# A change to a kernel

A Trainium2 kernel in raw Bass. Each change is traced through the code before it is run; then its result is given, and at the end why.

## The inputs

From the reference program:

~~~python
D_MODEL = 1024
BATCH = 1
SEQ = 512
DEPTH = 1
PLE_DIM = 256
HEAD_DIM = 64
FOX_HEADS = 8
SB_HEADS = 8
FOX_WIDTH = FOX_HEADS * HEAD_DIM
SB_WIDTH = SB_HEADS * HEAD_DIM
D_FF = 2816
Q_BLOCK = 128
EPS = 1e-6
FORGET_BIAS_INIT = 2.0
IN_SIZES = (FOX_WIDTH, FOX_WIDTH, FOX_WIDTH, FOX_HEADS, SB_WIDTH, SB_WIDTH, SB_WIDTH, D_MODEL, D_MODEL)
IN_WIDTH = 3 * FOX_WIDTH + FOX_HEADS + 3 * SB_WIDTH + 2 * D_MODEL
HY_WIDTH = 512
HY_ORDER = 2
SHORT_CONV = 3
FILTER_EMB = 33
FILTER_HIDDEN = 64
DECAY_TARGET = 1e-2
FAST_DECAY = 0.3
SLOW_DECAY = 1.5
MIN_DECAY = math.log(DECAY_TARGET) / SLOW_DECAY
MAX_DECAY = math.log(DECAY_TARGET) / FAST_DECAY
MLA_HEADS = 8
QK_NOPE = 64
QK_ROPE = 32
QK_DIM = QK_NOPE + QK_ROPE
V_DIM = 64
Q_LORA = 384
KV_LORA = 256
ATTN_WIDTH = MLA_HEADS * V_DIM
ROPE_THETA = 10000.0
IN_COLS = 4 * HY_WIDTH + Q_LORA + KV_LORA + QK_ROPE + ATTN_WIDTH + 2 * D_MODEL
_drawn_inputs = setup_inputs
def setup_inputs(seed=0):
    out = dict(first_inputs(seed))
    for name, value in second_inputs(seed + 1).items():
        if name != "x":
            out[name + "_2"] = value
    return out
def setup_inputs(seed=0):
    import zlib
    import numpy as np
    out = dict(_drawn_inputs(seed))
    spreads = {}
    factors = {'ffn1_norm': 2.677,
     'forget_bias': 33.728,
     'q_norm': 7.198,
     'k_norm': 7.061,
     'ffn2_norm': 3.365,
     'ple_norm': 26.434,
     'g_norm_2': 8.0,
     'b_gate_2': 21.549,
     'b_short_2': 8.0,
     'b_f1_2': 8.0,
     'freq_1_2': 8.0,
     'b_f2_2': 8.0,
     'freq_2_2': 8.0,
     'hy_bias_2': 3.904,
     'g_cq_2': 64.0,
     'w_uq_2': 2.817,
     'g_ckv_2': 64.0,
     'g_qn_2': 64.0,
     'g_kn_2': 64.0}
    for name, (base, spread) in spreads.items():
        noise = np.random.default_rng([zlib.crc32(name.encode()), seed]).standard_normal(out[name].shape)
        drawn = base * np.exp(spread * noise) if base else spread * noise
        out[name] = __import__('jax').numpy.asarray(drawn.astype(out[name].dtype))
    for name, factor in factors.items():
        out[name] = (out[name] * factor).astype(out[name].dtype)
    return out
~~~

## The kernel

This version passes the check below. Parts that the changes do not touch are left out, as marked.

~~~python
from contextlib import ExitStack
import math
import numpy as np
import concourse.bass as bass
from concourse import mybir
F32 = mybir.dt.float32
F32R = mybir.dt.float32r
ACT = mybir.ActivationFunctionType
ALU = mybir.AluOpType
AXX = mybir.AxisListType.X
P = 128
D = 1024
T = 512
DT = D // P
# ... lines 15 to 39 left out
BASE, RUNS = {}, []
# ... lines 41 to 43 left out
    BASE[_name] = _u
# ... lines 45 to 64 left out
def build(nc, wk, wd, wp, wq, x_in, p_in, vec_in, constf_in, constr_in, rope_in, decay_in, pos_in,
          wf1_in, wf2_in, wf3_in, hyb_in, out, hidden_dram, spec_dram, x_dram):
    ctx = ExitStack()
    def sem(name):
        return ctx.enter_context(nc.semaphore(name))
    with ctx:
        def keep(name, shape, dt=F32):
            return ctx.enter_context(nc.sbuf_tensor(name, shape, dt))
        h_hi = keep("h_hi", [P, DT, T], F32R)
        h_lo = keep("h_lo", [P, DT, T], F32R)
# ... lines 75 to 78 left out
        xT = keep("xT", [P, DT, T])
# ... lines 80 to 88 left out
        ident, block_ones, ones, before = (constf[:, i, :] for i in range(4))
        ident_r, neg_tri, neg_ones, mask_qk, mask_kq = (constr[:, i, :] for i in range(5))
        head_sq = [square, sumsq]
        def at(kib, name, shape, dt=F32):
            return nc.alloc_sbuf_tensor_at(name, shape, dt, offset=arena0 + int(kib * 1024))
        mid_hi = at(0, "mid_hi", [P, FH, T], F32R)
        mid_lo = at(22, "mid_lo", [P, FH, T], F32R)
        sig = at(44, "sig", [P, T])
# ... lines 97 to 126 left out
        gate = [at(64 + 4 * i, f"gate{i}", [P, 2, T]) for i in range(2)]
        gated = at(72, "gated", [P, 2, T])
        sum32 = at(76, "sum32", [P, T])
        p32 = at(52, "p32", [P, 2, T])
# ... lines 131 to 137 stand in the diff
        cq_lo = at(38, "cq_lo", [P, 3, T], F32R)
        ckv_hi = at(44, "ckv_hi", [P, 2, T], F32R)
        ckv_lo = at(48, "ckv_lo", [P, 2, T], F32R)
        mprob = [at(54 + 8 * i, f"mprob{i}", [P, TT, T]) for i in range(2)]
# ... lines 142 to 149 left out
        lat_sq = [square, sumsq, *(at(86 + 2 * i, f"lat_sq{i}", [P, T]) for i in range(3))]
        lat_factor = [rstd, at(102, "lat_factor", [P, T])]
# ... lines 152 to 173 left out
        def bank(b, n=512):
            return psum[:, 512 * b:512 * b + n]
        def col(name, i=0, p=P):
            return vec[0:p, VEC[name] + i:VEC[name] + i + 1]
        landed = [sem(f"landed{s}") for s in range(2)]
        hi_ready = sem("hi_ready")
        lo_ready = sem("lo_ready")
        unit_done = sem("unit_done")
# ... lines 182 to 214 left out
        next_hi = [0]
        def split_hi(act, u, k=0):
            s, w = u % 2, WIDTH[class_of[u]]
            act.wait_ge(landed[s], 16 * (u // 2 + 1) + k * 8)
            if not (isinstance(k, int) and u < 3):
                act.wait_ge(unit_done, u - 1 + k)
            act.activation(whi[s][:, 0:w], raw[s][:, 0:w], ACT.Copy).then_inc(hi_ready, 1)
        def split_hi_to(act, u):
            while next_hi[0] < min(u, UNITS):
                split_hi(act, next_hi[0])
                next_hi[0] += 1
# ... lines 226 to 241 left out
        def linear(pe, dst, u, m_hi, m_lo, n, first=0, chunk_ready=None, ready_base=0, signal=True):
            for c, (a, b) in enumerate(weight_chunks(u, first, n)):
                if chunk_ready is not None:
                    pe.wait_ge(chunk_ready, ready_base + c + 1)
                last = products(pe, dst, [(a, b, m_hi[:, c, :], m_lo[:, c, :])], start=c == 0, stop=c == n - 1)
            if signal:
                last.then_inc(unit_done, 1)
            return last
        def linear_by_token(pe, banks, u, j, of, s_hi, s_lo, chunk_ready=None, bank_ready={}, first=0, signal=True):
# ... lines 251 to 267 left out
        x_updated = sem("x_updated")
        squared = sem("squared")
        summed = sem("summed")
        counts = {"x": 2, "sq": 0, "sum": 0}
        def clear_sum(dve):
            dve.memset(sumsq[:, :], 0.0).then_inc(summed, 1)
            counts["sum"] += 1
        def add_square(dve, x, k=0, i=0):
            dve.wait_ge(summed, counts["sum"] + k)
            dve.tensor_tensor(square[:, :], x, x, ALU.mult).then_inc(squared, 1)
            counts["sq"] += 1
            dve.wait_ge(squared, counts["sq"] + k)
            dve.tensor_tensor(sumsq[:, :], sumsq[:, :], square[:, :], ALU.add).then_inc(summed, 1)
            counts["sum"] += 1
        gained_hi = sem("gained_hi")
        gained = sem("gained")
        counts["gain"] = 0
        def split_gained(dve, x, gain, o, k=0):
            fixed = isinstance(k, int)
            hi, lo = ((h[:, o, :] if fixed else h[:, bass.ds(o + k, 1), :].rearrange("p a t -> p (a t)"))
                      for h in (h_hi, h_lo))
            g = col(gain, o) if fixed else vec[:, bass.ds(VEC[gain] + o + k, 1)]
            dve.tensor_scalar(hi, x, g, None, ALU.mult).then_inc(gained_hi, 1)
            counts["gain"] += 1
            dve.wait_ge(gained_hi, counts["gain"] + k)
            dve.scalar_tensor_tensor(lo, x, g, hi.bitcast(F32), ALU.mult, ALU.subtract).then_inc(gained, 1)
        class Norm:
            signals = [sem(f"norm_{s}") for s in ("mean", "std", "rstd", "f32", "hi", "ready")]
            norms, tiles = 0, 0
            def __init__(self, x, n, gain, hi, lo, total, factor_at=rstd, stages=stage32):
                self.x, self.n, self.gain, self.hi, self.lo, self.total = x, n, gain, hi, lo, total
                self.factor_at, self.stages = factor_at, stages
                self.mean, self.std, self.rstd, self.f32, self.hi_made, self.ready = Norm.signals
                self.i, self.base = Norm.norms, Norm.tiles
                Norm.norms, Norm.tiles = Norm.norms + 1, Norm.tiles + n
            def tensor(self, pe):
                if self.i == 0:
# ... lines 305 to 319 stand in the diff
                    if splits and k in splits:
                        split_hi_to(act, splits[k])
            def vector(self, dve):
                dve.wait_ge(self.rstd, self.i + 1)
                for k in range(self.n + 1):
                    if k < self.n:
                        if k > 1:
                            dve.wait_ge(self.ready, self.base + k - 1)
                        dve.scalar_tensor_tensor(self.stages[k % 2], self.x[:, k, :], col(self.gain, k),
                                                 self.factor_at, ALU.mult, ALU.mult).then_inc(self.f32, 1)
                    if k:
                        dve.wait_ge(self.hi_made, self.base + k)
                        dve.tensor_tensor(self.lo[:, k - 1, :], self.stages[(k - 1) % 2],
                                          self.hi[:, k - 1, :].bitcast(F32), ALU.subtract).then_inc(self.ready, 1)
        class LateNorm(Norm):
            def __init__(self, x, n, gain, total, gained_base):
                Norm.__init__(self, x, 0, gain, h_hi, h_lo, total)
                self.n, self.base = n, gained_base
                self.ready = gained
        def update_x(dve, unit, o, k, b, scale, squares, gain):
            dve.wait_ge(unit_done, unit + 1 + k)
            x = xT[:, o, :] if isinstance(k, int) else xT[:, bass.ds(o + k, 1), :].rearrange("p a t -> p (a t)")
            dve.scalar_tensor_tensor(x, bank(b), scale, x, ALU.mult, ALU.add).then_inc(x_updated, 1)
            counts["x"] += 1
            if squares:
                dve.wait_ge(x_updated, counts["x"] + k)
# ... lines 346 to 348 left out
        def update_loop(dve, base, banks, scale, squares, gain=None):
            if squares:
                clear_sum(dve)
            dve.wait_ge(x_updated, counts["x"])
            c0 = dict(counts)
# ... lines 354 to 364 left out
        SUMS = {"ffn1": 9, "mix": 18, "ffn2": 27, "ple": 36, "block2": 45}
        XS = {"ffn1_0": 2, "out1": 18, "ffn2_0": 26, "ple": 42, "out2": 50}
        class FeedForward:
            signals = [sem(f"ffn_{s}") for s in ("gate", "sigmoid", "silu", "scaled", "mid", "mid_hi", "mid_ready")]
# ... lines 369 to 392 left out
            def tensor(self, pe):
                for half in range(2):
                    up, down, f0 = BASE[f"{self.name}_up{half}"], BASE[f"{self.name}_down{half}"], self.first + half * FH
                    def hidden_tile(f):
# ... lines 397 to 402 left out
                        linear(pe, bank(apart), up + 2 * f, h_hi, h_lo, DT, chunk_ready=self.norm.ready if apart else None,
                               ready_base=self.norm.base)
# ... lines 405 to 416 left out
                    def down_tile(b, k, first=False):
                        pe.wait_ge(lo_ready, down + b + 1 + k)
                        pe.wait_ge(x_updated, self.x_base + 8 * half + b - 1 + k)
                        linear(pe, bank(2 + b % 2), down + b, mid_hi, mid_lo, FH,
                               chunk_ready=self.ready if first else None, ready_base=f0)
# ... lines 422 to 425 left out
                    if half == 0 and self.order == 0:
                        filters.tensor_layer(pe, 1)
                    for b in range(2, DT):
                        down_tile(b, 0)
                        if half == 0 and b < 6:
                            filters.tensor_tile(pe, self.order, 2 * b - 4)
                            filters.tensor_tile(pe, self.order, 2 * b - 3)
                    if half == 0:
                        filters.tensor_unit(pe, self.order, 0)
            def scalar(self, act):
                for half in range(2):
                    up, f0 = BASE[f"{self.name}_up{half}"], self.first + half * FH
                    def sigmoid(f, k=0):
                        act.wait_ge(self.gate, f0 + f + 1 + k)
                        if f0 + f:
                            act.wait_ge(self.silu, f0 + f + k)
                        act.activation(sig[:, :], gate32[:, :], ACT.Sigmoid).then_inc(self.sig, 1)
                    if half == 0:
                        split_hi_to(act, up + 5)
                        self.norm.factor(act)
                        act.preload_act_table(ACT.Sigmoid)
                        sigmoid(0)
                        sigmoid(1)
                        split_hi_to(act, up + 6)
# ... lines 450 to 455 stand in the diff
                        split_hi_to(act, up + 4)
                    f = 1 if half else 2
                    with act.Fori(0, FH - 1 - f) as i:
                        split_hi(act, up + 2 * f + 2, i * 2)
                        sigmoid(f, i)
                        split_hi(act, up + 2 * f + 3, i * 2)
                    next_hi[0] = up + 2 * FH
                    split_hi_to(act, up + 2 * FH + 1)
                    sigmoid(FH - 1)
                    split_hi_to(act, up + 2 * FH + 2)
                    if half == 0:
                        filters.scalar_tiles(act, self.order, up + 2 * FH)
                        if self.order:
                            ple.load(act)
                        act.preload_act_table(ACT.Sigmoid)
                    split_hi_to(act, up + 2 * FH + DT)
            def vector(self, dve):
                dve.wait_ge(self.norm.rstd, self.norm.i + 1)
                for half in range(2):
                    up, f0 = BASE[f"{self.name}_up{half}"], self.first + half * FH
                    def hidden_tile(f, i, b):
                        u, n = up + 2 * f, f0 + f + 1 + i
                        dve.wait_ge(unit_done, u + 1 + i * 2)
                        dve.tensor_tensor(gate32[:, :], bank(b), rstd[:, :], ALU.mult).then_inc(self.gate, 1)
                        dve.wait_ge(self.sig, n)
                        dve.wait_ge(self.gate, n)
                        dve.tensor_tensor(silu[:, :], sig[:, :], gate32[:, :], ALU.mult).then_inc(self.silu, 1)
                        dve.wait_ge(self.silu, n)
                        dve.tensor_tensor(silu[:, :], silu[:, :], rstd[:, :], ALU.mult).then_inc(self.scaled, 1)
# ... lines 485 to 487 left out
                        hi, lo = ((m[:, f, :] if isinstance(i, int) else
                                   m[:, bass.ds(i + f, 1), :].rearrange("p a t -> p (a t)")) for m in (mid_hi, mid_lo))
                        dve.wait_ge(self.mid, n)
                        dve.tensor_copy(hi, mid32[:, :]).then_inc(self.mid_hi, 1)
                        dve.wait_ge(self.mid_hi, n)
                        dve.tensor_tensor(lo, mid32[:, :], hi.bitcast(F32), ALU.subtract).then_inc(self.ready, 1)
                        dve.wait_ge(self.ready, n)
# ... lines 495 to 500 stand in the diff
                    if half == 0:
                        dve.wait_ge(x_updated, counts["x"])
                        for b in range(DT):
                            update_x(dve, BASE[f"{self.name}_down0"] + b, b, 0, 2 + b % 2, 0.5, False, None)
                            if self.order == 0 and b < 2:
                                filters.vector_layer(dve, b)
                            if 2 <= b < 6:
                                filters.vector_tiles(dve, self.order, (2 * b - 4, 2 * b - 3))
                    else:
                        update_loop(dve, BASE[f"{self.name}_down1"], (2, 3), 0.5, True, self.next_gain)
        norm_ffn1 = LateNorm(xT, DT, "ffn1_norm", SUMS["ffn1"], 0)
        ffn1 = FeedForward(1, norm_ffn1, XS["ffn1_0"], None)
        norm_mix = Norm(xT, DT, "mix_norm", h_hi, h_lo, SUMS["mix"], bank(7), [bank(4), bank(5)])
        main = (slice(0, HD), slice(HD, P))
        other = (slice(HD, P), slice(0, HD))
        class FoxAttention:
            def __init__(self):
                (self.scores, self.maxed, self.neg, self.exped, self.inv, self.normed, self.turned, self.copied0,
                 self.copied1, self.summed, self.out_hi, self.out) = (
                    sem(f"fox_{x}") for x in ("scores", "maximum", "negated", "exped", "inverse", "normed",
# ... lines 521 to 591 left out
            def scalar(self, act):
                for t in range(TT):
                    self.scalar_exp(act, 0, t)
                split_hi_to(act, BASE["gate1"] + 3)
                for h in range(HEADS):
                    self.scalar_outputs(act, h)
                    split_hi_to(act, BASE["gate1"] + h + 4)
# ... lines 599 to 629 left out
            def vector(self, dve):
                self.vector_maximum(dve, 0)
                for h in range(HEADS):
                    total, inverse = self.cols(h, 1), self.cols(h, 2)
                    dve.wait_ge(self.exped, TT * (h + 1))
                    dve.reciprocal(inverse, total).then_inc(self.inv, 1)
                    dve.wait_ge(self.inv, h + 1)
                    for t in range(TT):
                        row = self.prob[h % 2][:, t, 0:(t + 1) * P]
                        dve.tensor_scalar(row, row, inverse[:, t:t + 1], None, ALU.mult).then_inc(self.normed, 1)
                    merge1.vector_gate(dve, h)
                    if h:
                        self.vector_outputs(dve, h - 1)
                    if h + 1 < HEADS:
                        self.vector_maximum(dve, h + 1)
                self.vector_outputs(dve, HEADS - 1)
# ... lines 646 to 651 left out
        class FoxProjections:
# ... lines 653 to 655 left out
                    sem(f"fox_{x}") for x in ("square", "head_sum", "std", "rstd", "f32", "hi", "qk_ready", "constants",
                                              "forget", "softplus", "v"))
            def unit(self, j):
                return BASE["fox_q"] + j if j < 2 else BASE["fox_k"] + j - 2
            def tensor(self, pe, norm):
                for j in range(9):
# ... lines 662 to 666 left out
                    if j < 8:
# ... lines 668 to 673 left out
                        linear(pe, bank(j % 4), u, h_hi, h_lo, DT, chunk_ready=norm.ready if j == 0 else None,
                               ready_base=norm.base)
# ... lines 676 to 813 left out
                self.hi, self.ready, self.v = (sem(f"stick_{x}") for x in ("hi", "qk_ready", "v"))
# ... lines 815 to 820 left out
            def tensor(self, pe):
                for j in range(2, 8):
                    self.tensor_unit(pe, j)
                for j in range(4):
                    pe.wait_ge(fox.out, HEADS)
                    pe.wait_ge(lo_ready, BASE["sb_v"] + j + 1)
                    linear_by_token(pe, (4, 5, 6, 7), BASE["sb_v"] + j, j, 4, h_hi, h_lo,
                                    bank_ready={7: (merge1.seven_read, 9)} if j == 0 else {})
                    if j == 0:
                        pe.wait_ge(self.ready, 24)
                        stick.tensor_z(pe, 0)
# ... lines 832 to 857 left out
            def vector(self, dve):
                for j in range(4):
                    for e in range(2):
                        dve.wait_ge(self.hi, 4 * j + 2 * e + 2)
                        dve.scalar_tensor_tensor(sq_lo[main[e], 2 * j + e, :], bank(j)[main[e], :], HD ** -0.5,
                                                 sq_hi[main[e], 2 * j + e, :].bitcast(F32), ALU.mult,
                                                 ALU.subtract).then_inc(self.ready, 1)
                    dve.wait_ge(self.ready, 4 * j + 2)
                    for e in range(2):
                        dve.tensor_copy(sq_lo[other[e], 2 * j + e, :],
                                        sq_lo[main[e], 2 * j + e, :].bitcast(F32)).then_inc(self.ready, 1)
                for j in range(4):
                    for e in range(2):
                        h = 2 * j + e
                        dve.wait_ge(self.hi, 17 + h)
                        dve.tensor_tensor(sk_both[other[e], h, :], bank(j)[main[e], :],
                                          sk_both[main[e], h, :].bitcast(F32), ALU.subtract).then_inc(self.ready, 1)
# ... lines 875 to 916 left out
            def tensor(self, pe):
                self.tensor_sums(pe, 0)
                pe.wait_ge(stickp.v, 2)
                self.tensor_z(pe, 1)
                merge1.tensor_part(pe, 0, 7)
                merge1.tensor_part(pe, 1, 6)
                for h in range(1, HEADS):
                    if h + 1 < HEADS:
                        self.tensor_z(pe, h + 1)
                    if h == 1:
                        merge1.tensor_part(pe, 2, 7)
                        merge1.tensor_part(pe, 3, 6)
                    elif h < 6:
                        merge1.tensor_part(pe, h + 2, 7)
                    else:
                        merge1.tensor_first_gate(pe, DT // 2 * (h - 6))
                    self.tensor_sums(pe, h)
                    self.tensor_outputs(pe, h - 1)
                self.tensor_outputs(pe, HEADS - 1)
# ... lines 936 to 956 left out
            def scalar(self, act):
                self.scalar_weight(act, 0)
                for h in range(1, HEADS):
                    self.scalar_softplus(act, h)
                    if h >= 2:
                        self.scalar_weight(act, h - 1)
                        self.scalar_output(act, h - 2)
                    if h in (1, 2, 4, 6):
                        split_hi_to(act, BASE["part1"] + {1: 3, 2: 4, 4: 5, 6: 6}[h])
                self.scalar_weight(act, HEADS - 1)
                self.scalar_output(act, HEADS - 2)
                split_hi_to(act, BASE["merge1"] + 3)
                self.scalar_output(act, HEADS - 1)
# ... lines 970 to 1006 left out
        class SplitMerge:
            signals = [sem(f"merge_{x}") for x in ("gate", "part", "sum", "hi", "ready", "half")]
# ... lines 1009 to 1014 left out
            def tensor(self, pe):
# ... lines 1016 to 1033 left out
                for b in range(DT):
# ... lines 1035 to 1039 left out
                    linear(pe, bank(b % 2), self.out_base + b, merged_hi, merged_lo, DT,
                           chunk_ready=self.ready if b == 0 else None, ready_base=self.sums)
            def scalar(self, act):
                for p in range(4):
                    for g in range(2):
                        b = 2 * p + g
                        act.wait_ge(unit_done, self.base + 3 * p + g + 1)
                        if p >= 2:
                            act.wait_ge(self.part, self.parts + DT + b - 3)
                        act.activation(gate[p % 2][:, g, :], bank(self.gate_bank(p, g)), ACT.Sigmoid,
                                       **self.bias(2 * b + 1)).then_inc(self.gate, 1)
                        split_hi_to(act, self.base + 3 * p + g + 3)
                    if p:
                        self.load(act, p - 1)
                    split_hi_to(act, self.base + 3 * p + 5)
                self.load(act, 3)
                split_hi_to(act, self.out_base + DT)
# ... lines 1057 to 1085 left out
        class FirstMerge(SplitMerge):
# ... lines 1087 to 1091 left out
            def gate_bank(self, p, g):
# ... lines 1093 to 1107 left out
            def tensor_part(self, pe, b, at_bank):
                u, g = BASE["part1"] + b // 2, b % 2
                if g == 0:
                    pe.wait_ge(lo_ready, u + 1)
# ... lines 1112 to 1122 left out
            def vector_part(self, dve, b, at_bank):
                dve.wait_ge(*((unit_done, BASE["part1"] + b // 2 + 1) if b % 2 else (self.half, b // 2 + 1)))
                dve.wait_ge(self.gate, b + 1)
                dve.tensor_tensor(xT[:, b, :], xT[:, b, :], bank(at_bank), ALU.mult).then_inc(self.part, 1)
            def tensor_first_gate(self, pe, first):
                if first == 0:
                    pe.wait_ge(lo_ready, self.base + 1)
                    pe.wait_ge(self.part, DT)
                linear_piece(pe, bank(7), self.base, h_hi, h_lo, first, DT // 2, DT)
            def wait_gate_banks(self, pe, p):
                pe.wait_ge(stick.weight, HEADS - 1 + p)
            def wait_other(self, pe, p):
                pe.wait_ge(stick.out, HEADS)
                if p:
                    pe.wait_ge(self.gate, self.gates + DT + 1)
            def vector(self, dve):
                self.vector_merge(dve)
                self.vector_update(dve, True, "ffn2_norm")
        merge1 = FirstMerge()
        norm_ffn2 = LateNorm(xT, DT, "ffn2_norm", SUMS["ffn2"], DT)
        ffn2 = FeedForward(2, norm_ffn2, XS["ffn2_0"], "ple_norm")
# ... lines 1144 to 1206 stand in the diff
        class LatentAttention:
            def __init__(self):
                (self.rope_landed, self.square, self.total, self.factor, self.f32, self.hi, self.lo, self.turn,
                 self.z_sig, self.z, self.v) = (
                    sem(f"latent_{x}") for x in ("rope_landed", "square", "total", "factor", "f32", "hi", "lo",
                                                 "key_turn", "z_sigmoid", "z", "v"))
                (self.q32, self.k32, self.k_rot, self.q_hi, self.q_lo, self.k_hi, self.k_lo, self.sq, self.sum,
                 self.q_factor, self.k_factor) = (
                    sem(f"mla_{x}") for x in ("q32", "k32", "k_rotated", "q_hi", "q_lo", "k_hi", "k_lo", "squares",
                                              "sums", "q_factor", "k_factor"))
                (self.scores, self.neg, self.exped, self.normed, self.turned, self.copied0,
                 self.copied1, self.out, self.y, self.y_hi, self.ready) = (
                    sem(f"mla_{x}") for x in ("scores", "negated", "exped", "normed", "transposed",
# ... lines 1220 to 1230 left out
            def tensor_latents(self, pe):
                u = BASE["mla_cq"]
                for j in range(6):
                    pe.wait_ge(lo_ready, u + j + 1)
                    if j:
                        pe.wait_ge(filters.spec, 14 if j == 1 else 16)
                    linear(pe, bank(j), u + j, h_hi, h_lo, DT, chunk_ready=norm_block2.ready if j == 0 else None,
                           ready_base=norm_block2.base)
                    if j == 3:
                        for c in range(3):
                            pe.wait_ge(self.square, c + 1)
# ... lines 1242 to 1377 left out
            def scalar_square(self, act, j):
                act.wait_ge(unit_done, BASE["mla_cq"] + j + 1)
                if j < 5:
                    act.activation(lat_sq[j][:, :], bank(j), ACT.Square).then_inc(self.square, 1)
                else:
                    act.wait_ge(self.turn, 3)
                    act.activation(sq_k[HD:QKD, :], bank(5)[HD:QKD, :], ACT.Square).then_inc(self.square, 1)
            def scalar_factor(self, act, i):
                act.wait_ge(self.total, i + 1)
                act.activation(std[:, :], bank(7 - i), ACT.Ln, scale=1.0 / ((3, 2)[i] * P),
                               bias=col("eps")).then_inc(self.factor, 1)
                act.wait_ge(self.factor, 2 * i + 1)
                act.activation(lat_factor[i][:, :], std[:, :], ACT.Exp, scale=-0.5).then_inc(self.factor, 1)
            def split_place(self, j, parts):
                return (parts[0][:, j, :] if j < 3 else parts[1][:, j - 3, :])
            def scalar_latent(self, act, j):
                act.wait_ge(self.f32, j + 1)
                act.activation(self.split_place(j, (cq_hi, ckv_hi)), stage32[j % 2][:, :], ACT.Copy).then_inc(self.hi, 1)
# ... lines 1396 to 1401 stand in the diff
                for j in range(1, 4):
                    split_hi_to(act, u + j + 2)
                    self.scalar_square(act, j)
# ... lines 1405 to 1416 left out
                act.preload_act_table(ACT.Sigmoid)
# ... lines 1418 to 1420 left out
            def scalar_z(self, act, j):
                act.wait_ge(unit_done, self.unit_z(j) + 1)
                act.activation(zs[:, j, :], bank(j), ACT.Sigmoid).then_inc(self.z_sig, 1)
            def scalar_key_square(self, act, h):
                act.wait_ge(unit_done, self.unit(h) + 1)
                if h:
                    act.wait_ge(self.sum, 2 * h - 1)
                act.activation(sq_k[0:HD, :], bank(1)[0:HD, :], ACT.Square).then_inc(self.sq, 1)
            def scalar_query_square(self, act, h):
                act.wait_ge(unit_done, self.unit(h) + 1)
                if h:
                    act.wait_ge(self.sum, 2 * h)
                act.activation(sq_q[0:QKD, :], bank(0)[0:QKD, :], ACT.Square).then_inc(self.sq, 1)
            def scalar_key_factor(self, act, h):
                act.wait_ge(self.sum, 2 * h + 1)
                act.activation(std[:, :], bank(2), ACT.Ln, scale=1.0 / QKD, bias=col("eps")).then_inc(self.k_factor, 1)
# ... lines 1437 to 1684 left out
        class Filters:
# ... lines 1686 to 1690 left out
                    sem(f"filter_{x}") for x in ("landed", "layer", "argument", "turn", "sine", "hidden_stored", "tile",
                                                 "f32", "bias", "hi", "ready", "even", "spectrum", "stored", "loaded"))
            def unit(self, o, m):
                return BASE[f"spectra{o}"] if m == 0 else BASE[f"spectra{o}_rest"] + m - 1
            def load(self, act, o):
                if o == 0:
                    act.dma_start(posT[:, :], pos_in).then_inc(self.landed, 16)
                    act.dma_start(wf1[:, :], wf1_in).then_inc(self.landed, 16)
                    act.dma_start(wf2[:, :], wf2_in).then_inc(self.landed, 16)
                else:
                    act.wait_ge(self.hid_stored, 16)
                    act.dma_start(hid[1][:, :], hidden_dram).then_inc(self.landed, 16)
                act.dma_start(wf3[:, :], wf3_in[:, 2 * o * T:2 * (o + 1) * T]).then_inc(self.landed, 16)
                act.dma_start(decay[:, :, :], decay_in).then_inc(self.landed, 16)
                act.dma_start(hyb[:, :], hyb_in[:, o, :]).then_inc(self.landed, 16)
# ... lines 1706 to 1711 left out
            def tensor_layer(self, pe, i):
                if i == 0:
                    pe.wait_ge(self.landed, self.LANDED[0])
# ... lines 1715 to 1718 left out
            def tensor_tile(self, pe, o, i):
# ... lines 1720 to 1722 left out
                elif i == 0:
                    pe.wait_ge(self.landed, self.LANDED[1])
                if i >= 2:
                    pe.wait_ge(self.f32, n - 1)
                side, t = self.TILES[i]
                pe.matmul(bank(4 + n % 2), hid[1][:, t * P:(t + 1) * P], wf3[:, side * T:(side + 1) * T],
                          start=True, stop=True).then_inc(self.tile, 1)
# ... lines 1730 to 1735 stand in the diff
                    for c, (w_hi, w_lo) in enumerate(weight_chunks(u, 4 * odd, 4)):
                        i = 4 * odd + c
                        if m == 0:
# ... lines 1739 to 1845 left out
            def tensor(self, pe):
                for i in range(8):
                    if i + 3 < 8:
                        self.tensor_unit(pe, i + 3)
                    elif i == 5:
                        pe.wait_ge(mla.copied0, 2 * HEADS)
                        merge2.tensor_gate(pe, 0, 6)
                    pe.wait_ge(self.conv, i + 1)
                    if i >= 2:
                        pe.wait_ge(*((self.ready, i - 1) if i < 6 else (self.copied, i - 5)))
                    for t in range(TT):
                        last = pe.transpose(psum[:, 512 * (4 + i % 2) + t * P:512 * (4 + i % 2) + (t + 1) * P],
                                            conv[i % 2][:, 256 * (t % 2) + t // 2:min(256 * (t % 2) + t // 2 + 256, T):2],
                                            ident)
                    last.then_inc(self.turned, 1)
# ... lines 1861 to 1891 left out
            def scalar(self, act):
                act.preload_act_table(ACT.Sigmoid)
                for j in range(9):
                    if j < 8:
                        act.wait_ge(unit_done, BASE["hy_in"] + j + 1)
                        if j >= 2:
                            act.wait_ge(self.turned, j - 1)
                        self.middle(act, j, bank(j % 4))
                        split_hi_to(act, BASE["hy_in"] + min(j + 5, 11))
                    if j:
                        i = j - 1
                        act.wait_ge(self.turned, i + 1)
                        dst = self.by_token(i, v_hi if i < 4 else x1tok)
                        act.activation(dst, self.turned_bank(i), ACT.Copy).then_inc(self.hi if i < 4 else self.copied, 1)
                    if j == 7:
                        merge2.scalar_gate(act, 0, 6)
            def vector(self, dve):
                for j in range(9):
                    if j < 8:
                        self.sides(dve, j, bank(j % 4))
                    if 1 <= j <= 4:
                        i = j - 1
                        dve.wait_ge(self.hi, i + 1)
                        dve.tensor_tensor(self.by_token(i, v_lo), self.turned_bank(i),
                                          self.by_token(i, v_hi).bitcast(F32), ALU.subtract).then_inc(self.ready, 1)
        hyena_in = HyenaInputs()
        class LongConvolution:
# ... lines 1919 to 1965 left out
            def tensor_forth(self, pe, j):
# ... lines 1967 to 1975 left out
                for g in range(4):
# ... lines 1977 to 1981 left out
                    linear(pe, bank(self.forth(j) + g), u, v_hi[:, t:t + 2, :], v_lo[:, t:t + 2, :], 2, first=2 * g,
                           chunk_ready=self.out if o and j == 0 and g < 2 else None, ready_base=t, signal=g == 3)
# ... lines 1984 to 2022 left out
            def scalar(self, act):
                o, base, here, there = self.o, BASE[f"long{self.o}"], 4 * self.o, self.forth(1)
# ... lines 2025 to 2126 left out
        class SecondMerge(SplitMerge):
# ... lines 2128 to 2131 left out
            def gate_bank(self, p, g):
# ... lines 2133 to 2170 left out
            def vector(self, dve):
                self.vector_merge(dve)
                self.vector_update(dve, False, None)
# ... lines 2174 to 2177 left out
        def _(sp):
# ... lines 2179 to 2185 left out
            for i in range(4):
                sp.wait_ge(x_updated, XS["out2"] + 2 * i + 2)
                sp.dma_start(out[:, 2 * i:2 * i + 2, :], xT[:, 2 * i:2 * i + 2, :]).then_inc(stored, 16)
            sp.wait_ge(stored, 64)
        @block.gpsimd
        def _(pool):
            pool.wait_ge(lo_ready, 2)
# ... lines 2193 to 2200 left out
        def _(act):
            act.dma_start(vec[:, 0:NVEC], vec_in).then_inc(vec_landed, 16)
            act.wait_ge(landed[0], 16)
            act.activation(first_hi[:, :], raw[0][:, 0:D], ACT.Copy).then_inc(hi_ready, 1)
            next_hi[0] = 1
            act.wait_ge(vec_landed, 16)
            for k in range(DT):
                act.wait_ge(x_landed[k // 2], 16)
                act.activation(h_hi[:, k, :], xT[:, k, :], ACT.Copy, scale=col("ffn1_norm", k)).then_inc(gained_hi, 1)
# ... lines 2210 to 2212 left out
            for k in range(DT):
                act.activation(first_square[:, k, :], xT[:, k, :], ACT.Square).then_inc(squared, 1)
            ffn1.scalar(act)
            split_hi_to(act, BASE["spectra0_rest"] + 1)
# ... lines 2217 to 2224 stand in the diff
            act.dma_start(x_dram, xT[:, :, :]).then_inc(x_stored, 16)
            foxp.scalar(act)
            fox.scalar(act)
            stickp.scalar(act)
            stick.scalar(act)
            merge1.scalar(act)
            split_hi_to(act, BASE["ffn2_up0"] + 2)
            ffn2.scalar(act)
# ... lines 2233 to 2240 stand in the diff
            act.dma_start(x_dram, xT[:, :, :]).then_inc(x_stored, 16)
            mla.scalar(act)
            hyena_in.scalar(act)
# ... lines 2244 to 2247 left out
        def _(dve):
            dve.memset(small[:, :], 0.0).then_inc(x_updated, 2)
# ... lines 2250 to 2252 left out
            dve.tensor_tensor(first_lo[:, :], raw[0][:, 0:D], first_hi[:, :].bitcast(F32),
                              ALU.subtract).then_inc(lo_ready, 1)
            for k in range(DT):
                dve.wait_ge(gained_hi, k + 1)
                dve.scalar_tensor_tensor(h_lo[:, k, :], xT[:, k, :], col("ffn1_norm", k), h_hi[:, k, :].bitcast(F32),
                                         ALU.mult, ALU.subtract).then_inc(gained, 1)
                if k == 1:
                    dve.wait_ge(hi_ready, 2)
                    dve.tensor_tensor(wlo[1][:, 0:D], raw[1][:, 0:D], whi[1][:, 0:D].bitcast(F32),
                                      ALU.subtract).then_inc(lo_ready, 1)
            for k in range(DT):
                dve.wait_ge(squared, k + 1)
                dve.wait_ge(summed, k + 1)
                dve.tensor_tensor(sumsq[:, :], sumsq[:, :], first_square[:, k, :], ALU.add).then_inc(summed, 1)
# ... lines 2267 to 2332 left out
    before = (i[:, None] < i[None, :]).astype(np.float32)
# ... lines 2334 to 2345 left out
    lo, hi = math.log(1e-2) / 1.5, math.log(1e-2) / 0.3
# ... lines 2347 to 2369 left out
def kernel(**inputs):
# ... lines 2371 to 2376 left out
    ks, ds = [], []
# ... lines 2378 to 2386 left out
    fq, fk, fv, fl, sq, sk, sv, gf, gs = [w1[:, a:b] for a, b in zip(
# ... lines 2388 to 2469 left out
~~~

## The check

Each version is built for the chip and then run in the instruction-level simulator with its race detector on. The run must end, and the outputs must be finite and agree with the reference within bounds. A version can fail by a data race, a semaphore race, a deadlock, NaN or inf, wrong values, a read of memory that it has not written, or a refusal by the build. The simulator fills memory that was never written with NaN and refuses most reads of bytes that still belong to an earlier tile.

## Change 1, to the kernel above

~~~diff
--- before.py
+++ after.py
@@ -131,7 +131,6 @@
         p_hi = at(56, "p_hi", [P, 2, T], F32R)
         p_lo = at(60, "p_lo", [P, 2, T], F32R)
         ple_gate = [at(44 + 2 * i, f"ple_gate{i}", [P, T]) for i in range(2)]
-        ple_add = at(48, "ple_add", [P, T])
         v32m = at(16, "v32m", [P, TT, T])
         zs = at(24, "zs", [P, 4, T])
         cq_hi = at(32, "cq_hi", [P, 3, T], F32R)
@@ -305,15 +304,16 @@
                     pe.wait_ge(const_landed, 16)
                 pe.wait_ge(summed, self.total)
                 pe.matmul(bank(7), ones, sumsq[:, :], start=True, stop=True).then_inc(self.mean, 1)
-            def factor(self, act):
-                act.preload_act_table_set("natural_log_exp_and_others")
+            def factor(self, act, table=True):
+                if table:
+                    act.preload_act_table_set("natural_log_exp_and_others")
                 act.wait_ge(self.mean, self.i + 1)
                 act.activation(std[:, :], bank(7), ACT.Ln, scale=1.0 / (self.n * P),
                                bias=col("eps")).then_inc(self.std, 1)
                 act.wait_ge(self.std, self.i + 1)
                 act.activation(self.factor_at, std[:, :], ACT.Exp, scale=-0.5).then_inc(self.rstd, 1)
             def scalar(self, act, splits=None):
-                self.factor(act)
+                self.factor(act, False)
                 for k in range(self.n):
                     act.wait_ge(self.f32, self.base + k + 1)
                     act.activation(self.hi[:, k, :], self.stages[k % 2], ACT.Copy).then_inc(self.hi_made, 1)
@@ -450,6 +450,8 @@
                     else:
                         split_hi_to(act, up + 2)
                         filters.scalar_unit(act, self.order, 0)
+                        if self.order:
+                            ple.scalar_inputs(act)
                         split_hi_to(act, up + 3)
                         sigmoid(0)
                         filters.store_unit(act, self.order, 0)
@@ -495,6 +497,8 @@
                     if half:
                         dve.wait_ge(unit_done, up)
                         filters.vector_unit(dve, self.order, 0)
+                        if self.order:
+                            ple.vector_inputs(dve)
                     hidden_tile(0, 0, 0 if half else 2)
                     with dve.Fori(0, FH - 1) as i:
                         hidden_tile(1, i, 0)
@@ -1144,63 +1148,67 @@
         class LayerEmbedding:
             def __init__(self, norm, x_base):
                 self.norm, self.x_base, self.base = norm, x_base, BASE["ple"]
-                self.landed, self.hi, self.p_ready, self.gate, self.sig, self.add = (
-                    sem(f"ple_{x}") for x in ("landed", "p_hi", "p_ready", "gate", "sigmoid", "add"))
+                self.landed, self.hi, self.p_ready, self.gate, self.sig, self.add, self.square = (
+                    sem(f"ple_{x}") for x in ("landed", "p_hi", "p_ready", "gate", "sigmoid", "add", "square"))
+            def banks(self, b):
+                return bank(2 * (b % 4)), bank(2 * (b % 4) + 1)
             def tensor(self, pe):
-                def tile(b, k, first=False):
-                    pe.wait_ge(lo_ready, self.base + b + 1 + k)
-                    pe.wait_ge(x_updated, self.x_base + b - 1 + k)
-                    linear(pe, bank(b % 2), self.base + b, h_hi, h_lo, DT, signal=False,
-                           chunk_ready=self.norm.ready if first else None, ready_base=self.norm.base)
-                    if first:
+                for b in range(DT):
+                    gate_bank, add_bank = self.banks(b)
+                    pe.wait_ge(lo_ready, self.base + b + 1)
+                    if b == 1:
+                        pe.wait_ge(x_updated, self.x_base)
+                    elif b == 3:
+                        pe.wait_ge(self.norm.std, self.norm.i + 1)
+                    elif b >= 4:
+                        pe.wait_ge(summed, SUMS["block2"] - DT + b - 3)
+                    linear(pe, gate_bank, self.base + b, h_hi, h_lo, DT, signal=False,
+                           chunk_ready=self.norm.ready if b == 0 else None, ready_base=self.norm.base)
+                    if b == 0:
                         pe.wait_ge(self.p_ready, 1)
-                    linear(pe, bank(2 + b % 2), self.base + b, p_hi, p_lo, 2, first=DT)
-                tile(0, 0, True)
-                self.norm.tensor(pe)
-                tile(1, 0)
-                for b in range(2, DT):
-                    tile(b, 0)
+                    linear(pe, add_bank, self.base + b, p_hi, p_lo, 2, first=DT)
+                    if b == 0:
+                        self.norm.tensor(pe)
             def load(self, act):
                 act.wait_ge(filters.f32, 16)
                 act.dma_start(p32[:, :, :], p_in).then_inc(self.landed, 16)
-            def scalar(self, act):
+            def scalar_inputs(self, act):
                 act.wait_ge(self.landed, 16)
                 act.activation(p_hi[:, :, :], p32[:, :, :], ACT.Copy).then_inc(self.hi, 1)
-                self.norm.factor(act)
-                act.preload_act_table(ACT.Sigmoid)
-                def sigmoid(b, k):
-                    act.wait_ge(self.gate, b + 1 + k)
-                    act.activation(ple_gate[b][:, :], ple_gate[b][:, :], ACT.Sigmoid).then_inc(self.sig, 1)
-                with act.Fori(0, DT // 2 - 1) as i:
-                    for b in range(2):
-                        split_hi(act, self.base + 2 + b, i * 2)
-                        sigmoid(b, i * 2)
-                next_hi[0] = self.base + DT
-                split_hi_to(act, self.base + DT + 1)
-                for b in range(2):
-                    sigmoid(b, DT - 2)
-                split_hi_to(act, self.base + DT + 2)
-            def vector(self, dve):
+            def vector_inputs(self, dve):
                 dve.wait_ge(self.hi, 1)
                 dve.tensor_tensor(p_lo[:, :, :], p32[:, :, :], p_hi[:, :, :].bitcast(F32),
                                   ALU.subtract).then_inc(self.p_ready, 1)
+            def scalar(self, act):
+                self.norm.factor(act)
+                act.preload_act_table(ACT.Sigmoid)
+                for b in range(DT):
+                    split_hi_to(act, self.base + b + 3)
+                    act.wait_ge(self.gate, b + 1)
+                    act.activation(ple_gate[b % 2][:, :], ple_gate[b % 2][:, :], ACT.Sigmoid).then_inc(self.sig, 1)
+                    act.wait_ge(x_updated, self.x_base + b + 1)
+                    act.activation(self.banks(b)[0], xT[:, b, :], ACT.Square).then_inc(self.square, 1)
+            def vector(self, dve):
                 dve.wait_ge(self.norm.rstd, self.norm.i + 1)
                 clear_sum(dve)
                 dve.wait_ge(x_updated, counts["x"])
-                c0 = dict(counts)
-                with dve.Fori(0, DT // 2) as i:
-                    for b in range(2):
-                        dve.wait_ge(unit_done, self.base + b + 1 + i * 2)
-                        dve.tensor_tensor(ple_gate[b][:, :], bank(b), rstd[:, :], ALU.mult).then_inc(self.gate, 1)
-                        dve.wait_ge(self.sig, b + 1 + i * 2)
-                        dve.tensor_tensor(ple_add[:, :], ple_gate[b][:, :], bank(2 + b), ALU.mult).then_inc(self.add, 1)
-                        dve.wait_ge(self.add, b + 1 + i * 2)
-                        x = xT[:, bass.ds(i * 2 + b, 1), :].rearrange("p a t -> p (a t)")
-                        dve.tensor_tensor(x, x, ple_add[:, :], ALU.add).then_inc(x_updated, 1)
-                        counts["x"] += 1
-                        dve.wait_ge(x_updated, counts["x"] + i * 2)
-                        add_square(dve, x, i * 2)
-                counts.update({"x": c0["x"] + DT, "sq": c0["sq"] + DT, "sum": c0["sum"] + DT})
+                for b in range(DT):
+                    gate_bank, add_bank = self.banks(b)
+                    dve.wait_ge(unit_done, self.base + b + 1)
+                    dve.tensor_tensor(ple_gate[b % 2][:, :], gate_bank, rstd[:, :], ALU.mult).then_inc(self.gate, 1)
+                    if b:
+                        self.vector_sum(dve, b - 1)
+                    dve.wait_ge(self.sig, b + 1)
+                    dve.tensor_tensor(add_bank, ple_gate[b % 2][:, :], add_bank, ALU.mult).then_inc(self.add, 1)
+                    dve.wait_ge(self.add, b + 1)
+                    dve.tensor_tensor(xT[:, b, :], xT[:, b, :], add_bank, ALU.add).then_inc(x_updated, 1)
+                    counts["x"] += 1
+                self.vector_sum(dve, DT - 1)
+            def vector_sum(self, dve, b):
+                dve.wait_ge(self.square, b + 1)
+                dve.wait_ge(summed, counts["sum"])
+                dve.tensor_tensor(sumsq[:, :], sumsq[:, :], self.banks(b)[0], ALU.add).then_inc(summed, 1)
+                counts["sum"] += 1
         norm_ple = LateNorm(xT, DT, "ple_norm", SUMS["ple"], 2 * DT)
         ple = LayerEmbedding(norm_ple, XS["ple"])
         norm_block2 = Norm(xT, DT, "g_norm", h_hi, h_lo, SUMS["block2"], bank(7), [bank(4), bank(5)])
@@ -1396,6 +1404,8 @@
             def scalar_latents(self, act):
                 u = BASE["mla_cq"]
                 split_hi_to(act, u + 2)
+                act.wait_ge(unit_done, u + 1)
+                split_hi_to(act, u + 3)
                 self.scalar_square(act, 0)
                 for m in range(1, 4):
                     filters.store_unit(act, 1, m)
@@ -1730,6 +1740,8 @@
             def tensor_unit(self, pe, o, m):
                 u = self.unit(o, m)
                 pe.wait_ge(lo_ready, u + 1)
+                if o and m:
+                    pe.wait_ge(*((ple.square, 8) if m == 2 else (summed, SUMS["block2"] - 1)))
                 if m == 2:
                     pe.wait_ge(self.spec, 8 * o + 2)
                 for odd in range(2):
@@ -2217,8 +2229,10 @@
             act.wait_ge(filters.hid_stored, 16)
             act.dma_start(constr32[:, :, :], constr_in).then_inc(constr_landed, 16)
             split_hi_to(act, BASE["spectra0_rest"] + 2)
+            act.preload_act_table_set("natural_log_exp_and_others")
             filters.scalar_unit(act, 0, 1)
-            norm_mix.scalar(act, {0: BASE["fox_q"], 4: BASE["fox_q"] + 1})
+            split_hi_to(act, BASE["fox_q"])
+            norm_mix.scalar(act, {3: BASE["fox_q"] + 1})
             filters.scalar_unit(act, 0, 2)
             filters.scalar_unit(act, 0, 3)
             act.wait_ge(x_updated, XS["out1"])
@@ -2233,8 +2247,10 @@
             split_hi_to(act, BASE["ple"] + 2)
             ple.scalar(act)
             mla.load(act)
+            act.preload_act_table_set("natural_log_exp_and_others")
             filters.scalar_unit(act, 1, 1)
-            norm_block2.scalar(act, {0: BASE["mla_cq"], 4: BASE["mla_cq"] + 1})
+            split_hi_to(act, BASE["mla_cq"])
+            norm_block2.scalar(act, {3: BASE["mla_cq"] + 1})
             filters.scalar_unit(act, 1, 2)
             filters.scalar_unit(act, 1, 3)
             act.wait_ge(x_updated, XS["out2"])
~~~

### Trace

1. Hunks in order.
 - `ple_add` at 48 KiB goes.
 - `Norm.factor` gains `table=True`; `Norm.scalar` calls `self.factor(act, False)`.
 - ffn half 1, order 1: ACT gains `ple.scalar_inputs`, DVE gains `ple.vector_inputs`. Buffers are p32 (52 KiB), p_hi (56), p_lo (60).
 - `LayerEmbedding` is unrolled. Tile b uses banks 2*(b%4) and 2*(b%4)+1, ACT writes Square into the gate bank, and a new semaphore `square` appears.
 - `scalar_latents` splits unit u+2 earlier.
 - `Filters.tensor_unit` gets a wait for o=1, m≥1.
 - Both norm sequences in the ACT main preload a table earlier and move two splits.

2. PE bank reuse in the new ple. Tiles 0..3 take banks (0,1), (2,3), (4,5), (6,7); tiles 4..7 repeat them.
 - Tile 0 has no bank wait, but `chunk_ready=self.norm.ready` is `gained` with base 16. That count rises inside ffn2's last update loop. The down product already waited for the mid tiles, so the DVE reads of hidden banks are behind it.
 - Tile 1 waits `x_updated` ≥ 42 = XS["ple"], so the down banks 2,3 have been read.
 - Tile 2 uses banks 4,5, where filter tiles landed in half 0. Those are consumed before ACT's `ple.load`, which waits `filters.f32` ≥ 16, and ACT's half 1 sigmoids follow that.
 - Tile 3 uses bank 7, which holds the mean. It waits `norm.std`, incremented by the Ln that reads bank 7.

3. Tiles 4..7 wait `SUMS["block2"] - DT + b - 3`: 38, 39, 40, 41. The sum stands at 36, `clear_sum` makes 37, and `vector_sum(0)` makes 38. Tile 4 therefore starts after DVE has read the square in bank 0. Is bank 1 free as well? x update 0 reads it, ACT waits for `x_updated` 43 before Square 0, and `vector_sum(0)` waits for that square. Tile 7 (41) follows sum 3 likewise. The last value is 37+8 = 45 = SUMS["block2"].

4. Could the three engines form a cycle?
 - ACT b=0: `split_hi_to(base+3)` splits base+2 and waits `unit_done` base+1; then gate 1, sigmoid, `x_updated` 43, Square.
 - DVE b=0: unit base, gate 1, sig 1, add, x update 43. DVE b=1: unit base+1, gate 2, then `vector_sum(0)` waiting square 1, then sig 2.
 - ACT reaches square 1 without needing gate 2. PE tile 2 needs base+2's split, which ACT issues before gate 1.
 - Tile 4 needs sum 38, which needs only tiles 0 and 1. Middle trip b=4: DVE needs unit base+4, then square 4; PE tile 5 needs 39, made in that trip's predecessor, b=2.
 - Last trip: `split_hi_to(base+10)` splits base+9 and waits `unit_done` base+8, which tile 7 supplies. No cycle shows.

5. Same-bank traffic in one tile. DVE reads gate bank b and increments `gate`; ACT waits `gate` b+1 before the sigmoid and only afterwards writes Square to that bank; DVE waits `square` b+1 before reading it. The add bank is touched by DVE alone after `unit_done`, and its in-place write and next read are separated by `self.add`. The Trainium skill treats two engines in one bank and quadrant as a collision, so these waits are the required ones, and each is present.

6. Operand legality. `tensor_tensor(add_bank, ple_gate, add_bank)` has one PSUM input, as do the x update and the sum; the skill's PSUM page allows at most one for VectorE. Outputs in PSUM are fp32, four bytes. ACT writing fp32 to PSUM is legal.

7. `ple_gate[b % 2]` reuse: the gate write of tile 2 follows DVE's own wait `add` ≥ 1. `sumsq` memset follows `norm.rstd`, so the mean matmul has read it; `vector_sum` waits `summed` at counts["sum"] each time (37, 38, ...). The removed path also stops incrementing both `squared` and counts["sq"], so they stay consistent.

8. Moved inputs. ACT issues the p32 DMA in half 0 and waits `landed` 16 in half 1; p_hi is written, then `hi`; DVE waits it and writes p_lo, then `p_ready`; PE waits `p_ready` 1 at tile 0. ACT order is `scalar_unit`, inputs, `split_hi_to(up + 3)`; DVE order is `vector_unit`, inputs, hidden tile. Neither waits for something the other issues later. Do p_hi and p_lo at 56..64 KiB alias something live in ffn2 half 1? mid ends at 44 and sig is at 44, while other arena entries are left out. The printed lines show no live overlap, and this stays a residual risk.

9. Tables. The preload now sits before `filters.scalar_unit(…, 1)`; only Copy splits and that unit's work lie between it and Ln. The unit's functions are left out. Ple reloads with its own `factor` default, then Sigmoid; Square is called under that set. The skill says cheap filler functions are in every set but does not list Square there, and says a compiler pass loads before each activation needing it.

10. Split moves. `split_hi_to(BASE["fox_q"])` splits the third rest unit if three precede fox_q, waiting for m=1 done, which the preceding `scalar_unit(act, 0, 1)` presupposes. At k=3 instead of 4, unit fox_q's split waits for m=2; m=2's printed waits are lo_ready and spec 2, not norm tiles. The order-1 case has the same form, plus square 8, which ACT issued at ple's end. In `scalar_latents`, `unit_done` u+1 was already needed by `scalar_square(0)`, and PE's j=0 needs no later ACT step.

11. `tensor_unit` for o=1. m=1 and m=3 wait `summed` 44, sum 6 done: banks 0..5 are clear. m=2 waits `square` 8, which shows x update 7 (bank 7) read and the square in bank 6 written, but not sum 7 reading bank 6. Does m=2 write bank 6? The bank lines are left out. `norm_block2.tensor` waits `summed` 45 on PE; if it precedes m=2, the read is covered anyway, but that order is left out too. The wait values themselves are reachable: square 8 and sum 44 need only ple's units.

12. After ple: x count 42+8 = 50 = XS["out2"]. `norm_block2` writes bank 7 after `summed` 45, past the last x update. Its DVE stages in banks 4,5 follow sum 6 in DVE order, and Square 6 precedes that sum.

13. Weighing: no printed line yields a certain fault. The riskiest new access is ACT's Square into a gate bank that PE will refill; it is closed by `pe.wait_ge(summed, SUMS["block2"] - DT + b - 3)`. A possible race of m=2 with sum 7 on bank 6, and an arena alias at 56..64 KiB, remain unproved. The forecast is that the version passes.

Verdict before the run: it passes the check (chance of passing: 69 in 100).

### Result

The version passed the check. It also gave the right result on a Trainium2 chip.

## Why change 1 passed

A near version deadlocked:

~~~text
DeadlockException: Deadlock detected!
simulate(): machine quiescent with 43 timeline(s) still parked — deadlock:
  core 0 I-13647: parked on SemWait { wait: SyncWait { sync_type: semaphore, id: 103, ant_name: Some("lo_ready"), wait_mode: sem_ge_reg, wait_value: None, wait_reg: Some("SP_tmp_344") }, receive_overhead_ns: 0 }
  core 0 I-1984: parked on SemWait { wait: SyncWait { sync_type: semaphore, id: 125, ant_name: Some("ffn_gate"), wait_mode: sem_ge_imm, wait_value: Some(34), wait_reg: None }, receive_overhead_ns: 4 }
[cut]
~~~

From that version to this one:

~~~diff
--- before.py
+++ after.py
@@ -451,10 +451,10 @@
                         split_hi_to(act, up + 2)
                         filters.scalar_unit(act, self.order, 0)
+                        if self.order:
+                            ple.scalar_inputs(act)
                         split_hi_to(act, up + 3)
                         sigmoid(0)
                         filters.store_unit(act, self.order, 0)
                         split_hi_to(act, up + 4)
-                        if self.order:
-                            ple.scalar_inputs(act)
                     f = 1 if half else 2
                     with act.Fori(0, FH - 1 - f) as i:
~~~

The change could most easily have broken where ACT and DVE each take on the ple input work inside half 1 of `ffn2`. DVE runs `ple.vector_inputs(dve)` before `hidden_tile(0, 0, 0 if half else 2)`. Its first line is `dve.wait_ge(self.hi, 1)`, so no gate of that half is signalled until ACT has made `p_hi`. In this version ACT runs `ple.scalar_inputs(act)` before `sigmoid(0)`. The inputs need only the p32 DMA, started in half 0 by `ple.load(act)`.

The near version called `ple.scalar_inputs(act)` after `sigmoid(0)`. ACT then waits at `act.wait_ge(self.gate, f0 + f + 1 + k)` for a gate that DVE makes only after `hi`, and ACT increments `hi` only after that wait: a cycle.

The message shows `ffn_gate` parked at 34. FH is 11 (`mid_hi` spans 22 KiB in tiles of 2 KiB), so 34 = 22 + 11 + 0 + 1 if `ffn2` starts at 22, which is inferred. DVE's park on `ple_p_hi` is likely but lies in the cut part. The `lo_ready` wait through `SP_tmp_344` is likely a weight load downstream. The rule, that in-order engines must not each wait for what the other issues later, follows from the code and the message.

The trace in hindsight. Step 8 decided it: it set ACT's order (`scalar_unit`, inputs, split) beside DVE's and found neither waiting on the other's later work. It did not name `sigmoid(0)`, whose gate wait is the danger.

One detail in step 4 is false: sum 39 is "made in that trip's predecessor, b=2". The middle trip is b=4; 39 is made by `vector_sum(1)` in trip 2, two trips earlier, and the predecessor, trip 3, makes 40. The conclusion stands.

Steps 8, 9, 10 and 11 leaned on left-out lines. The race detector's clean run settles step 11's bank 6 question for the simulator. On the chip, the right result is one good run and no proof of order.

To carry over. When paired work is inserted into the streams of two engines, check that the producer's half comes before any wait on that engine which the consumer can satisfy only after its own half.
